# A change to a kernel

A Trainium2 kernel in Tile. Each change is traced through the code before it is run; then its result is given, and at the end why.

## The inputs

From the reference program:

~~~python
D_MODEL = 1024
BATCH = 1
SEQ = 512
DEPTH = 2
CTX_LEN = 256
GRID_W = 64
N_MIXERS = 3
N_MOD = 9
MACARON_WEIGHT = 0.5
D_FF = 256 * ((8 * D_MODEL // 3 + 255) // 256)
NORM_EPS = 1e-6
ROPE_THETA = 10000.0
Q_BLOCK = 128
DA_HEAD_DIM = 64
DA_HEADS = D_MODEL // (2 * DA_HEAD_DIM)
DA_WIDTH = DA_HEADS * 2 * DA_HEAD_DIM
HG_KEY = 128
HG_VAL = 128
HG_HEADS = D_MODEL // HG_VAL
HG_KW = HG_HEADS * HG_KEY
HG_VW = HG_HEADS * HG_VAL
HG_CHUNK = 64
GQA_HEAD_DIM = 128
GQA_Q_HEADS = D_MODEL // GQA_HEAD_DIM
GQA_KV_HEADS = GQA_Q_HEADS // 4
GQA_GROUP = GQA_Q_HEADS // GQA_KV_HEADS
GQA_Q_W = GQA_Q_HEADS * GQA_HEAD_DIM
GQA_KV_W = GQA_KV_HEADS * GQA_HEAD_DIM
N_DA = (DEPTH + N_MIXERS - 1) // N_MIXERS
N_HG = (DEPTH + N_MIXERS - 2) // N_MIXERS
N_GQA = (DEPTH + N_MIXERS - 3) // N_MIXERS
kernel_name = "hybrid_interleaved_dit_block"
_drawn_inputs = setup_inputs
def setup_inputs(seed: int = 0) -> dict:
    key = jax.random.key(seed)
    ks = jax.random.split(key, 24)
    def nrm(k, shape, scale):
        return scale * jax.random.normal(k, shape, jnp.float32)
    def gain(k, shape):
        return 1.0 + 0.02 * jax.random.normal(k, shape, jnp.float32)
    return {
        "x": nrm(ks[0], (BATCH, SEQ, D_MODEL), 1.0),
        "c": nrm(ks[1], (BATCH, D_MODEL), 1.0),
        "ctx": nrm(ks[2], (BATCH, CTX_LEN, D_MODEL), 1.0),
        "c_ctx": nrm(ks[3], (D_MODEL,), 1.0),
        "w_mod": nrm(ks[4], (DEPTH, D_MODEL, N_MOD * D_MODEL), 0.5 * D_MODEL ** -0.5),
        "b_mod": nrm(ks[5], (DEPTH, N_MOD * D_MODEL), 0.01),
        "norm_g": gain(ks[6], (DEPTH, 6, D_MODEL)),
        "ffn_w_in": nrm(ks[7], (DEPTH, 2, D_MODEL, 2 * D_FF), D_MODEL ** -0.5),
        "ffn_w_out": nrm(ks[8], (DEPTH, 2, D_FF, D_MODEL), D_FF ** -0.5),
        "da_w_qkv": nrm(ks[9], (N_DA, D_MODEL, 3 * DA_WIDTH), D_MODEL ** -0.5),
        "da_lambda": nrm(ks[10], (N_DA, 4, DA_HEAD_DIM), 0.1),
        "da_subln": gain(ks[11], (N_DA, 2 * DA_HEAD_DIM)),
        "da_w_o": nrm(ks[12], (N_DA, DA_WIDTH, D_MODEL), DA_WIDTH ** -0.5),
        "hg_w_in": nrm(ks[13], (N_HG, D_MODEL, 3 * HG_KW + 2 * HG_VW), D_MODEL ** -0.5),
        "hg_lower_bound": nrm(ks[14], (2, DEPTH, HG_KW), 0.5),
        "hg_norm": gain(ks[15], (N_HG, HG_VAL)),
        "hg_w_o": nrm(ks[16], (N_HG, HG_VW, D_MODEL), HG_VW ** -0.5),
        "gqa_w_qkv": nrm(ks[17], (N_GQA, D_MODEL, GQA_Q_W + 2 * GQA_KV_W), D_MODEL ** -0.5),
        "gqa_q_norm": gain(ks[18], (N_GQA, GQA_HEAD_DIM)),
        "gqa_k_norm": gain(ks[19], (N_GQA, GQA_HEAD_DIM)),
        "gqa_w_o": nrm(ks[20], (N_GQA, GQA_Q_W, D_MODEL), GQA_Q_W ** -0.5),
    }
def setup_inputs(seed=0):
    import zlib
    import numpy as np
    out = dict(_drawn_inputs(seed))
    spreads = {}
    factors = {'norm_g': 3.425, 'da_subln': 7.79, 'hg_lower_bound': 5.276, 'hg_norm': 8.0}
    for name, (base, spread) in spreads.items():
        noise = np.random.default_rng([zlib.crc32(name.encode()), seed]).standard_normal(out[name].shape)
        drawn = base * np.exp(spread * noise) if base else spread * noise
        out[name] = jnp.asarray(drawn.astype(out[name].dtype))
    for name, factor in factors.items():
        out[name] = (out[name] * factor).astype(out[name].dtype)
    return out
~~~

## The kernel

This version passes the check below. Parts that the changes do not touch are left out, as marked.

~~~python
import bisect
import math
from contextlib import ExitStack
import concourse.bass as bass
import concourse.tile as tile
from concourse import mybir
from concourse._compat import with_exitstack
F32 = mybir.dt.float32
F32R = mybir.dt.float32r
U32 = mybir.dt.uint32
AF = mybir.ActivationFunctionType
ALU = mybir.AluOpType
AX = mybir.AxisListType
PSUM = bass.MemoryType.PSUM
DRAM = bass.MemoryType.DRAM
P = 128
D = 1024
KC = D // P
NLAT = 512
NCTX = 256
NTOK = NLAT + NCTX
LT = NLAT // P
CT = NCTX // P
NT = LT + CT
DFF = 2816
FC = DFF // P
EPS = 1e-6
HEADS = 8
NPAIR = HEADS // 2
LAM_INIT = 0.8 - 0.6 * math.exp(-0.3 * 0)
GROUPS = [(0, 1), (1, 3), (4, 3), (7, 3), (10, 3), (13, 3), (16, 3), (19, 3)]
# ... lines 32 to 57 left out
):
    nc = tc.nc
    ctx.enter_context(tc.manual_schedule())
    def pool(name, bufs=1, space=None, side=None):
        kw = {}
        if space is not None:
            kw["space"] = space
        if side is not None:
            kw["side"] = side
        return tc.tile_pool(name=name, bufs=bufs, reuse_waits="tile", **kw)
    dram = ctx.enter_context(tc.tile_pool(name="dram", bufs=1, space=DRAM))
# ... lines 69 to 71 left out
    sm = ctx.enter_context(pool("sm", 4))
    cur = {}
    def tmp(shape, dtype=F32):
        return cur["tmp"].tile(shape, dtype, tag="tmp", name="tmp")
# ... lines 76 to 78 left out
    def ps_mm(shape):
        return mmp.tile(shape, F32, tag="mm", name="mm")
    def ps_tp(shape):
        return tpp.tile(shape, F32, tag="tp", name="tp")
    def ps_gv(shape):
        return gvp.tile(shape, F32, tag="gv", name="gv")
    x_d = dram.tile([NT, P, D], F32, name="x_d")
    gg_d = [dram.tile([2, D], F32, name=f"gg_d{i}") for i in range(6)]
    on_d = [[dram.tile([P, NTOK], F32, name=f"on_d{l}_{h}") for h in range(HEADS)] for l in range(2)]
    st_d = {
        (p, w): dram.tile([2, 2, 4, 32, NTOK], F32, name=f"st_d{p}{w}") for p in range(NPAIR) for w in "qk"
    }
    ident = per.tile([P, P], F32, name="ident")
    ones = per.tile([P, 1], F32, name="ones")
    epsc = per.tile([P, 1], F32, name="epsc")
    halfc = per.tile([P, 1], F32, name="halfc")
    cs = per.tile([P, KC, 32], F32, name="cs")
    bm = per.tile([P, 2, 9, KC], F32, name="bm")
    ng = per.tile([P, 2, 6, KC], F32, name="ng")
    modF = per.tile([P, 2, 9, KC, 2], F32, name="modF")
    Af = per.tile([P, 6, KC, 2], F32, name="Af")
    GGf = per.tile([P, 6, 2, KC], F32, name="GGf")
    craw = sm.tile([P, KC, 2], F32, name="craw", bufs=1)
# ... lines 102 to 107 left out
    class Jobs:
        def __init__(self):
            self.jobs = []
            self.pos = {}
            self.loaded = 0
            self.done = 0
            self.raws = {}
            self.res = {}
            self.limit = 0
            self.load_limit = 1 << 30
            self.gates = {}
            self.open = {True}
            self.units = []
        def add(self, key, src, shape, use, gate=None, unit=False):
            self.pos[key] = len(self.jobs)
            if gate is not None:
                self.gates[len(self.jobs)] = gate
            if unit:
                self.units.append(len(self.jobs))
            self.jobs.append((key, src, shape, use))
        def load_to(self, n):
            while self.loaded < min(n, len(self.jobs), self.load_limit):
                key, src, shape, _ = self.jobs[self.loaded]
                r = rawp.tile(shape, F32, tag="raw", name="raw")
                nc.sync.dma_start(out=r, in_=src)
                self.raws[self.loaded] = r
                self.loaded += 1
        def upto(self, n):
            n = min(n, self.limit, len(self.jobs))
            while self.done < n and self.gates.get(self.done, True) in self.open:
                self.load_to(self.done + 1)
                key, _, _, use = self.jobs[self.done]
                self.res[key] = use(self.raws.pop(self.done))
                self.done += 1
                self.load_to(self.done + 3)
        def look(self, key, ahead):
            j = bisect.bisect_right(self.units, self.pos[key]) + ahead - 1
            self.upto(self.units[min(j, len(self.units) - 1)] + 1)
        def need(self, key, ahead=0):
            self.upto(self.pos[key] + 1)
            if ahead:
                self.look(key, ahead)
            return self.res.pop(key)
    J = Jobs()
    def split(dst_hi, dst_lo, src):
        nc.scalar.copy(out=dst_hi, in_=src)
        nc.vector.tensor_tensor(out=dst_lo, in0=src, in1=dst_hi.bitcast(F32), op=ALU.subtract)
    def conv_unit(raw):
        n = raw.shape
        hl = hlp.tile([P, 2] + list(n[1:]), F32R, tag="hl", name="hl")
        split(hl[:, 0], hl[:, 1], raw)
        return hl
    def conv_wo(raw):
        hl = cur["wo"].tile([P, 2, D], F32R, tag="wo", name="wo")
        split(hl[:, 0], hl[:, 1], raw)
        return hl
    def conv_on(l, h):
        def use(raw):
            n = NTOK if l == 0 else NLAT
            o = cur["oT"][:, h] if h < 6 else cur["fp"].tile([P, 2, NTOK], F32R, tag="a", name="oa", bufs=3)
            split(o[:, 0, :n], o[:, 1, :n], raw)
            return o
        return use
    class Mods:
        def __init__(self):
            self.steps = iter(())
            self.left = 0
            self.pend = []
            self.loaded = []
        def start(self, parts, rings):
            self.parts = list(parts)
            self.todo = [(l, part, k) for (l, part) in parts for k in range(KC)]
            self.rings = rings
            self.ri = 0
            self.loaded = []
            self.left = len(parts) * (KC + 3)
            self.steps = self.run()
            for _ in rings:
                self.load()
        def load(self):
            if self.todo:
                l, part, k = self.todo.pop(0)
                pl, tag = self.rings[self.ri % len(self.rings)]
                self.ri += 1
                r = pl.tile([P, D], F32, tag=tag, name="mw", bufs={"mr": 2, "a": 3, "wo": 3}[tag])
                nc.sync.dma_start(out=r, in_=w_mod[l, k * P:(k + 1) * P, part * D:(part + 1) * D])
                self.loaded.append(r)
        def run(self):
            for (l, part) in self.parts:
# ... lines 197 to 232 left out
                if kind == 2:
                    nc.tensor.transpose(g[0:16, 0:128], GGf[:, si].rearrange("p m c -> p (m c)"), ident)
                    gt = sm.tile([16, P], F32, tag="gt", name="gt", bufs=1)
                    nc.vector.tensor_copy(gt, g[0:16, 0:128])
                    nc.gpsimd.dma_start(out=gg_d[si].rearrange("m (c p) -> (m c) p", p=P), in_=gt)
                yield
        def step(self, n=1):
            for _ in range(n):
                if self.left:
                    next(self.steps, None)
                    self.left -= 1
        def pace(self, slots):
            self.step(-(-self.left // max(slots, 1)))
    M = Mods()
    def load_gg(si):
        g = []
        for m in range(2):
            g.append(cur["mr"].tile([P, D], F32, tag="mr", name="gg"))
            nc.gpsimd.dma_start(out=g[m], in_=gg_d[si][m:m + 1, :].to_broadcast([P, D]))
        return g
    def rstd_of(src, n=1024.0):
        junk = tmp([P, D])
        ms = sm.tile([P, 1], F32, tag="ms", name="ms")
        nc.scalar.activation(out=junk, in_=src, func=AF.Square, scale=1.0 / math.sqrt(n), accum_out=ms)
        r = sm.tile([P, 1], F32, tag="rs", name="rs")
        nc.gpsimd.tensor_tensor(out=r, in0=ms, in1=epsc, op=ALU.add)
        nc.gpsimd.tensor_tensor(out=r, in0=r, in1=halfc, op=ALU.pow)
        return r
    class Ticker:
        def __init__(self):
            self.gen = None
            self.acc = 0.0
            self.every = 1.0
        def __call__(self, cost):
            self.acc += cost
            while self.acc >= self.every:
                self.acc -= self.every
                if self.gen is not None:
                    next(self.gen, None)
        def finish(self):
            if self.gen is not None:
                for _ in self.gen:
                    pass
            self.gen = None
    class Events:
        def __init__(self, events):
            self.events = sorted(events, key=lambda e: e[0])
            self.n = 0
        def __call__(self, cost=None):
            self.n += 1
            while self.events and (cost is None or self.events[0][0] <= self.n):
                self.events.pop(0)[1]()
    class Boundary:
        def __init__(self, si, y, xt, gg, nxt, nt, last=False, spill=False):
            self.si, self.y, self.xt, self.gg, self.nxt, self.nt = si, y, xt, gg, nxt, nt
            self.last, self.spill = last, spill
            self.r = {}
            self.r2 = {}
            self.hT = None
            self.units = 0
            self.rest = {}
        def stage_a(self, t):
            self.r[t] = rstd_of(self.y[:, t])
        def stage_b(self, t):
            y = self.y
            nc.vector.scalar_tensor_tensor(
                out=y[:, t], in0=y[:, t], scalar=self.r[t], in1=self.gg[0 if t < LT else 1], op0=ALU.mult, op1=ALU.mult)
            eng = nc.vector if t == self.nt - 1 else nc.gpsimd
            eng.tensor_tensor(out=self.xt[:, t], in0=self.xt[:, t], in1=y[:, t], op=ALU.add)
        def stage_n(self, t):
            xt = self.xt
            if self.last:
                nc.sync.dma_start(out=out[t * P:(t + 1) * P, :], in_=xt[:, t])
                return
            self.r2[t] = rstd_of(xt[:, t])
            if self.spill:
                nc.scalar.dma_start(out=x_d[t], in_=xt[:, t])
        def stage_c(self, t):
            if not self.last:
                nc.scalar.activation(out=self.y[:, t], in_=self.xt[:, t], func=AF.Copy, scale=self.r2[t])
# ... lines 313 to 367 left out
        def stream(self, mm):
            self.advance(2)
            self.flush(-1)
            for j in range(2 * self.nt):
                self.advance(j + 3)
                mm(j // 4, (2 * (j % 4), 2 * (j % 4) + 1))
                self.flush(j)
        def flush(self, j):
            for f, t in self.rest.get(j, ()):
                f(t)
    def new_hT():
        return per.tile([P, KC, 2, NTOK], F32R, tag="hT", name="hT")
    PASSES = ((0, 0), (0, 1), (1, 0))
    def mm_k(ps_ap, w, mv, k, nk=KC):
        for i, (a, b) in enumerate(PASSES):
            nc.tensor.matmul(
                out=ps_ap, lhsT=w[a], rhs=mv[b],
                start=(k == 0 and i == 0), stop=(k == nk - 1 and i == 2))
    def proj(w, hT, pt, a, b, tick=None):
        for k in range(KC):
            mm_k(pt, (w[:, 0, k], w[:, 1, k]), (hT[:, k, 0, a:b], hT[:, k, 1, a:b]), k)
            if tick:
                tick(3 * (b - a) / 2400.0)
    limits = {}
    def unit_src(ap, k=KC):
        return ap.rearrange("p (k f) -> p k f", k=k)
    def add_ffn(l, i):
        for c in range(FC):
            for gu in range(2):
                J.add(("w", l, i, c, gu), unit_src(w_in[l, i, c, gu]), [P, KC, P], conv_unit, unit=True)
            J.add(("wo", l, i, c), w_out[l, i, c * P:(c + 1) * P, :], [P, D], conv_wo,
                  gate=(l, i, [c0 for c0, n in GROUPS if c0 <= c < c0 + n][0]))
        limits["ffn", l, i] = len(J.jobs) + 3
# ... lines 401 to 407 left out
    def add_o(l, tag, wsrc):
        for h in range(HEADS):
            if h == 6:
                limits[tag + "o"] = len(J.jobs)
            n = NTOK if l == 0 else NLAT
            J.add((tag + "on", h), on_d[l][h][:, :n], [P, n], conv_on(l, h))
            J.add((tag + "wo", h), wsrc[h * P:(h + 1) * P, :], [P, D], conv_unit if h < 6 else conv_wo, unit=h < 6)
# ... lines 415 to 428 left out
    add_ffn(1, 1)
    def out_tile(t, aT, wos, y, firstg, tick=None, small=False):
        n = len(aT)
        po = None if small else ps_mm([P, D])
# ... lines 433 to 452 left out
    def ffn(l, i, fp, xt, B0, nt, nxt, mods, last=False, spill=False):
# ... lines 454 to 459 left out
        slots = 2 * FC - 8
        J.open.add((l, i, 0))
        for gi, (c0, gn) in enumerate(GROUPS):
            aT = []
            wos = []
            for c in range(c0, c0 + gn):
# ... lines 466 to 471 left out
                    def part(w, ps, b, ks):
                        sl = slice(256 * b, 256 * b + 256)
                        for k in ks:
                            mm_k(ps[:, sl], (w[:, 0, k], w[:, 1, k]), (B0.hT[:, k, 0, sl], B0.hT[:, k, 1, sl]), k)
                    late = []
                    def mm(b, ks):
                        part(wg, pg, b, ks)
                        if late:
                            part(wu, pu, *late.pop())
                        late.append((b, ks))
                        if b == 1 and ks[0] == 0 and mods:
                            M.start(mods, [(cur["mr"], "mr")] * 2)
                        if b == nt // 2 - 1 and ks[0] == 4:
                            J.look(("w", l, i, c, 1), 1)
# ... lines 486 to 515 left out
                a = fp.tile([P, 2, NTOK], F32R, tag="a", name="a", bufs=3)
# ... lines 517 to 524 left out
        B = Boundary(si, y, xt, gg, nxt, nt, last, spill)
        B.tail(lambda t, T: out_tile(t, aT, wos, y, False, T))
        return B
    def open_ffn(st, i):
        cur["tmp"] = st.enter_context(pool(f"tmp{i}", 3))
        cur["mr"] = st.enter_context(pool(f"mr{i}", 2))
        cur["wo"] = st.enter_context(pool(f"wo{i}", 3))
        cur["fp"] = st.enter_context(pool(f"ffn{i}"))
        return cur["fp"]
    def y_tile():
        return cur["y"].tile([P, NT, D], F32, tag="y", name="y")
    with ExitStack() as st:
# ... lines 537 to 539 left out
        xt = fp.tile([P, NT, D], F32, tag="x", name="xt")
        B0 = Boundary(None, y0, xt, None, 0, NT)
        def load_x(t):
            src = x[t * P:(t + 1) * P, :] if t < LT else xc[(t - LT) * P:(t - LT + 1) * P, :]
            nc.sync.dma_start(out=xt[:, t], in_=src)
# ... lines 545 to 558 left out
        N_, C_ = B0.stage_n, B0.stage_c
        B0.rest = {2: [(N_, 4), (N_, 5)], 3: [(C_, 4), (C_, 5)]}
        B = ffn(0, 0, fp, xt, B0, NT, 1, [(0, q) for q in range(2, 8)], spill=True)
        first = (ps_mm([P, D]), ps_mm([P, D]))
        wu = [J.need(("dqk", 0, 0, ab)) for ab in range(2)]
        def part(ab, b, ks):
            sl = slice(256 * b, 256 * b + 256)
            for k in ks:
                mm_k(first[ab][:, sl], (wu[ab][:, 0, k], wu[ab][:, 1, k]), (B.hT[:, k, 0, sl], B.hT[:, k, 1, sl]), k)
        late = []
        def mm_first(b, ks):
            part(0, b, ks)
            if late:
                part(1, *late.pop())
            late.append((b, ks))
# ... lines 574 to 576 left out
    def o_groups(tag, groups, ykey, nt, tick):
        y = cur[ykey]
        for gi, hs in enumerate(groups):
            aT = []
            wos = []
            for h in hs:
                aT.append(J.need((tag + "on", h)))
                tick(1.0)
                wos.append(J.need((tag + "wo", h)))
                tick(1.0)
            for t in range(nt):
                out_tile(t, aT, wos, y, gi == 0, tick, True)
    lamN = per.tile([P, 1], F32, name="lamN")
    sub8 = per.tile([P, 1], F32, name="sub8")
    lbv = per.tile([P, 2, HEADS], F32, name="lbv")
    oml = per.tile([P, 2, HEADS], F32, name="oml")
    hgn = per.tile([P, 1], F32, name="hgn")
    y_st = ExitStack()
    with ExitStack() as st:
        dp = st.enter_context(pool("da"))
        pst = ExitStack()
        pp = pst.enter_context(pool("dproj"))
        J.limit = limits["da"]
        J.load_limit = limits["do"]
        CSt = pp.tile([P, 2, NLAT], F32, name="CSt")
        nc.sync.dma_start(out=CSt, in_=rope_cs)
        lp = pp.tile([P, 4, 64], F32, tag="rt", name="lp", bufs=3)
        nc.sync.dma_start(out=lp, in_=da_lam.to_broadcast([P, 256]).rearrange("p (a b) -> p a b", a=4))
        nc.sync.dma_start(out=sub8, in_=da_sub)
        nc.sync.dma_start(out=hgn, in_=hg_ng)
        lb = pp.tile([P, 2, 2, HEADS], F32, tag="rt", name="lb", bufs=3)
        nc.sync.dma_start(out=lb, in_=hg_lb)
        lq = sm.tile([P, 2, 64], F32, tag="gt", name="lq", bufs=1)
        lv = lp.rearrange("p (a two) b -> p a two b", two=2)
        nc.vector.tensor_tensor(out=lq, in0=lv[:, :, 0], in1=lv[:, :, 1], op=ALU.mult)
        ls = sm.tile([P, 2], F32, tag="ls", name="ls", bufs=1)
        nc.vector.reduce_sum(out=ls, in_=lq, axis=AX.X)
        le = sm.tile([P, 2], F32, tag="le", name="le", bufs=1)
# ... lines 615 to 618 left out
        lm = sm.tile([P, 2, HEADS], F32, tag="lm", name="lm", bufs=1)
# ... lines 620 to 624 left out
        nc.vector.reciprocal(out=lm, in_=lm)
        for dd in range(2):
            nc.vector.tensor_tensor(out=lb[:, :, dd], in0=lb[:, :, dd], in1=lm, op=ALU.mult)
        nc.vector.tensor_tensor(out=lbv, in0=lb[:, :, 0], in1=lb[:, :, 1], op=ALU.add)
        nc.vector.tensor_tensor(out=lbv, in0=lbv, in1=lb[:, :, 0], op=ALU.subtract)
        nc.vector.tensor_scalar(out=oml, in0=lbv, scalar1=-1.0, scalar2=1.0, op0=ALU.mult, op1=ALU.add)
        stk = {}
        def load_stack(p, j):
            kst = dp.tile([P, NTOK], F32R, tag="kst", name="kst", bufs=3)
            qst = dp.tile([P, 2, NTOK], F32R, tag="qst", name="qst", bufs=3)
            nc.sync.dma_start(out=kst.bitcast(F32), in_=st_d[p, "k"][:, :, j].rearrange("v a i t -> (v a) i t"))
            for v in range(2):
                for dup in range(2):
                    nc.sync.dma_start(out=qst[64 * dup:64 * dup + 64, v].bitcast(F32), in_=st_d[p, "q"][v, :, j])
            stk[p, j] = (kst, qst)
        def attn(p, vh):
            items = [(hh, t) for hh in range(2) for t in range(NT)]
            state = {}
            aTs = {}
            def scores_softmax(hh, t):
                n = NTOK if t < LT else NCTX
                pts = []
                sums = sm.tile([P, 2], F32, tag="sums", name="sums")
                for m in range(2):
                    kst, qst = stk[p, 2 * hh + m]
                    sc = ps_mm([P, D])
                    for v in range(2):
                        lhs = qst[:, v, t * P:(t + 1) * P]
                        if t < LT:
                            nc.tensor.matmul(out=sc[:, 0:NLAT], lhsT=lhs, rhs=kst[:, 0:NLAT], start=(v == 0), stop=(v == 1))
                        nc.tensor.matmul(out=sc[:, n - NCTX:n], lhsT=lhs, rhs=kst[:, NLAT:NTOK], start=(v == 0), stop=(v == 1))
                    mx = sm.tile([P, 1], F32, tag="mx", name="mx")
                    nc.vector.reduce_max(out=mx, in_=sc[:, :n], axis=AX.X)
                    nm = sm.tile([P, 1], F32, tag="nm", name="nm")
                    nc.vector.tensor_scalar(out=nm, in0=mx, scalar1=-0.125, scalar2=None, op0=ALU.mult)
                    pt = dp.tile([P, NTOK], F32, tag="pt", name="pt", bufs=4)
                    nc.scalar.activation(out=pt[:, :n], in_=sc[:, :n], func=AF.Exp, scale=0.125, bias=nm,
                                         accum_out=sums[:, m:m + 1])
                    pts.append(pt)
                state[hh, t] = (pts, sums, n)
            def combine(hh, t):
                pts, sums, n = state[hh, t]
                rc = sm.tile([P, 2], F32, tag="rc", name="rc")
                nc.vector.reciprocal(out=rc, in_=sums)
                c1 = sm.tile([P, 1], F32, tag="c1", name="c1")
                nc.vector.tensor_tensor(out=c1, in0=rc[:, 1:2], in1=lamN, op=ALU.mult)
                nc.vector.tensor_scalar(out=pts[0][:, :n], in0=pts[0][:, :n], scalar1=rc[:, 0:1], scalar2=None, op0=ALU.mult)
                nc.vector.scalar_tensor_tensor(
                    out=pts[0][:, :n], in0=pts[1][:, :n], scalar=c1, in1=pts[0][:, :n], op0=ALU.mult, op1=ALU.add)
            def transp(hh, t):
                pts, _, n = state.pop((hh, t))
                nk = n // P
                if t % 2 == 0:
                    aTs[hh, t // 2] = dp.tile([P, NT, 2, 256], F32R, tag="aT", name="aT", bufs=2)
                aT = aTs[hh, t // 2]
                c = (t % 2) * P
                step = 3 if nk == NT else 2
                for k0 in range(0, nk, step):
                    tp = ps_tp([P, step, P])
                    for kk in range(step):
                        nc.tensor.transpose(tp[:, kk], pts[0][:, (k0 + kk) * P:(k0 + kk + 1) * P], ident)
                    split(aT[:, k0:k0 + step, 0, c:c + P], aT[:, k0:k0 + step, 1, c:c + P], tp)
            ofs = {}
            def av(hh, b):
                aT = aTs.pop((hh, b))
                ot = ps_gv([P, 512])
                ks = list(range(NT)) if b < 2 else [LT, LT + 1]
                for n_, kk in enumerate(ks):
                    for i_, (u, v) in enumerate(PASSES):
                        nc.tensor.matmul(
                            out=ot[:, 0:256], lhsT=vh[hh][:, kk, u], rhs=aT[:, n_, v],
                            start=(n_ == 0 and i_ == 0), stop=(n_ == len(ks) - 1 and i_ == 2))
                if b == 0:
                    ofs[hh] = dp.tile([P, NTOK], F32, tag="of", name="of", bufs=2)
                nc.scalar.copy(out=ofs[hh][:, b * 256:b * 256 + 256], in_=ot[:, 0:256])
            def finish(hh):
                of = ofs.pop(hh)
                r = sm.tile([P, NT], F32, tag="r2", name="r2", bufs=2)
                for (j0, j1) in ((0, LT), (LT, NT)):
                    sq = dp.tile([P, NLAT], F32, tag="sq", name="sq", bufs=1)
                    nc.scalar.activation(out=sq[:, 0:(j1 - j0) * P], in_=of[:, j0 * P:j1 * P], func=AF.Square)
                    yield
                    ot = ps_gv([P, 512])
                    for j in range(j1 - j0):
                        nc.tensor.matmul(out=ot[:, j:j + 1], lhsT=sq[:, j * P:(j + 1) * P], rhs=ones, start=True, stop=True)
                    nc.vector.tensor_scalar(out=r[:, j0:j1], in0=ot[:, 0:j1 - j0], scalar1=1.0 / P, scalar2=EPS,
                                            op0=ALU.mult, op1=ALU.add)
                nc.gpsimd.tensor_tensor(out=r, in0=r, in1=halfc.to_broadcast([P, NT]), op=ALU.pow)
                yield
                for (j0, j1) in ((0, LT), (LT, NT)):
                    ot = ps_gv([P, 512])
                    for j in range(j0, j1):
                        nc.tensor.matmul(out=ot[:, (j - j0) * P:(j - j0 + 1) * P], lhsT=r[:, j:j + 1].to_broadcast([P, P]),
                                         rhs=ident, start=True, stop=True)
                    nc.vector.scalar_tensor_tensor(
                        out=of[:, j0 * P:j1 * P], in0=of[:, j0 * P:j1 * P], scalar=sub8, in1=ot[:, 0:(j1 - j0) * P],
                        op0=ALU.mult, op1=ALU.mult)
                    yield
                nc.sync.dma_start(out=on_d[0][2 * p + hh], in_=of)
# ... lines 724 to 726 left out
            def work():
                if fin and next(fin[0], 1) == 1:
                    fin.pop(0)
            for idx in range(n + 2):
                if 1 <= idx <= n:
                    combine(*items[idx - 1])
                if idx >= 2:
                    h1, t1 = items[idx - 2]
                    transp(h1, t1)
                if idx < n:
                    hh, t = items[idx]
                    scores_softmax(hh, t)
                    if t == NT - 1 and hh == 0:
                        load_stack(p, 3)
                yield
                if avs:
                    h2, b2 = avs.pop()
                    av(h2, b2)
                    if b2 == 2:
                        fin.append(finish(h2))
                else:
                    work()
                if idx >= 2 and t1 % 2 == 1:
                    avs.append((h1, t1 // 2))
                yield
            h2, b2 = avs.pop()
            av(h2, b2)
            fin.append(finish(h2))
# ... lines 755 to 757 left out
        T = Ticker()
        for p in range(NPAIR):
            T.every = 47.0 / 33
            for wi, w in enumerate("qk"):
                ab_t = pp.tile([P, 2, NTOK], F32, tag="ab", name="ab_t")
                for ab in range(2):
                    if p == 0 and wi == 0:
                        nc.scalar.copy(out=ab_t[:, ab], in_=first[ab][:, 0:NTOK])
                        continue
                    u = J.need(("dqk", p, wi, ab), 2)
                    for (a0, a1) in ((0, NLAT), (NLAT, NTOK)):
                        pl = ps_tp([P, 512])
                        proj(u, hT, pl[:, 0:a1 - a0], a0, a1, T)
                        nc.scalar.copy(out=ab_t[:, ab, a0:a1], in_=pl[:, 0:a1 - a0])
                hl = pp.tile([P, 2, 2, NTOK], F32R, tag="qkhl", name="qkhl")
                for ab in range(2):
                    t1 = pp.tile([P, NLAT], F32, tag="rt", name="t1", bufs=3)
                    t2 = pp.tile([P, NLAT], F32, tag="rt", name="t2", bufs=3)
                    nc.gpsimd.tensor_tensor(out=t2, in0=ab_t[:, 1, 0:NLAT], in1=CSt[:, 1 - ab], op=ALU.mult)
                    nc.vector.tensor_tensor(out=t1, in0=ab_t[:, 0, 0:NLAT], in1=CSt[:, ab], op=ALU.mult)
                    nc.vector.tensor_tensor(out=t1, in0=t1, in1=t2, op=ALU.subtract if ab == 0 else ALU.add)
                    split(hl[:, 0, ab, 0:NLAT], hl[:, 1, ab, 0:NLAT], t1)
                split(hl[:, 0, :, NLAT:], hl[:, 1, :, NLAT:], ab_t[:, :, NLAT:])
                for v in range(2):
                    for ab in range(2):
                        nc.sync.dma_start(out=st_d[p, w][v, ab].rearrange("j i t -> (j i) t"),
                                            in_=hl[:, v, ab].bitcast(F32))
            vh = [dp.tile([P, NT, 2, P], F32R, tag="vh", name="vh", bufs=3) for _ in range(2)]
            wv = [J.need(("dv", p, 0), 1), J.need(("dv", p, 1), 1)]
            for t2_ in range(NT // 2):
# ... lines 788 to 796 left out
                for hh in range(2):
                    sl = slice(2 * t2_, 2 * t2_ + 2)
                    split(vh[hh][:, sl, 0], vh[hh][:, sl, 1], pv[:, :, hh * P:(hh + 1) * P])
            T.finish()
            for j in range(3):
                load_stack(p, j)
# ... lines 803 to 809 left out
        T.every = 50.0 / 34
        o_groups("d", [(0, 1, 2), (3, 4, 5)], "yo", NT, T)
        T.finish()
    def mixer_tail(l, tag, si, nt, nxt, fp, xp):
        for t in range(nt):
            nc.gpsimd.dma_start(out=xp[:, t], in_=x_d[t])
        gg = load_gg(si)
        J.load_limit = 1 << 30
        J.limit = limits[("da", "hg")[l] + "o2"]
        aT = [J.need((tag + "on", h)) for h in (6, 7)]
        wos = [J.need((tag + "wo", h)) for h in (6, 7)]
        B = Boundary(si, cur["yo"], xp, gg, nxt, nt)
        J.upto(J.limit)
        B.tail(lambda t, T: out_tile(t, aT, wos, cur["yo"], False, T))
        return B
    with ExitStack() as st:
        fp = open_ffn(st, 1)
        xp = fp.tile([P, NT, D], F32, tag="x", name="xp")
        B = mixer_tail(0, "d", 1, NT, 2, fp, xp)
        J.limit = limits["ffn", 0, 1]
        B = ffn(0, 1, fp, xp, B, NT, 3, [(0, 8)] + [(1, q) for q in range(0, 3)])
        J.limit = limits["ffn", 1, 0]
        B = ffn(1, 0, fp, xp, B, NT, 4, [(1, q) for q in range(3, 9)], spill=True)
        vfirst = (ps_mm([P, 4, 256]), ps_mm([P, 4, 256]))
        wv = [J.need(("hi", 0, 0)), J.need(("hi", 0, 1))]
        def part(j, b, ks):
            t = 2 * b + j
            for k in ks:
                mm_k(vfirst[j][:, b], (B.hT[:, k, 0, t * P:(t + 1) * P], B.hT[:, k, 1, t * P:(t + 1) * P]),
                     (wv[k // 4][:, 0, k % 4], wv[k // 4][:, 1, k % 4]), k)
# ... lines 840 to 844 left out
    with ExitStack() as st:
# ... lines 846 to 848 left out
        mk = hp.tile([P, 7, P], U32, name="mk")
        nc.sync.dma_start(out=mk, in_=lmask)
        def blk(ap, L):
            return ap.rearrange("p (n two l) -> p n two l", two=2, l=L)
        def scan(h, F, Kt, qv, gs, v2):
            hh = h % 2
            Qt = hp.tile([P, 2, NLAT], F32, tag="Qt", name="Qt", bufs=1)
            kd = hp.tile([P, NLAT], F32, tag="kd", name="kd", bufs=1)
# ... lines 857 to 859 left out
            att = hp.tile([P, NT, NLAT], F32, tag="att", name="att", bufs=1)
            diag = att.rearrange("p s t -> p (s t)")[:, 0:LT * (NLAT + P)].rearrange("p (i w) -> p i w", i=LT)[:, :, 0:P]
            packs = {}
            def pack(lev):
                L = 1 << (lev - 1)
                Kp = hp.tile([P, NLAT], F32, tag="Kp", name="Kp", bufs=2)
                Qp = hp.tile([P, NLAT], F32, tag="Qp", name="Qp", bufs=2)
                for d in range(2):
                    nc.scalar.copy(out=blk(Kp, L)[:, :, d], in_=blk(Kt[:, d, 0:NLAT], L)[:, :, d])
                    nc.scalar.copy(out=blk(Qp, L)[:, :, 1 - d], in_=blk(Qt[:, d], L)[:, :, 1 - d])
                packs[lev] = (Kp, Qp)
# ... lines 871 to 877 left out
            T = F
            for lev in range(1, 11):
                L = 1 << (lev - 1)
# ... lines 881 to 909 left out
                if lev < 10:
# ... lines 911 to 922 left out
                    if lev <= 8:
                        nb = NTOK // (2 * L)
                        Tn = hp.tile([P, 2, nb], F32, tag=f"T{lev % 2}", name="Tn", bufs=1)
                        Tv = T.rearrange("p d (n two) -> p d n two", two=2)
                        nc.vector.tensor_tensor(out=Tn, in0=Tv[:, :, :, 0], in1=Tv[:, :, :, 1], op=ALU.mult)
                        T = Tn
# ... lines 929 to 935 left out
            of = hp.tile([P, NLAT], F32, tag="of", name="of", bufs=1)
            nc.scalar.copy(out=of, in_=ot)
            sq = hp.tile([P, NLAT], F32, tag="sq", name="sq", bufs=1)
# ... lines 939 to 943 left out
            r = sm.tile([P, LT], F32, tag="r4", name="r4")
# ... lines 945 to 955 left out
        T = Ticker()
        v2 = None
        for h in range(HEADS):
            T.every = (33.0 + (15 if h % 2 == 0 else 0)) / 16
            if h % 2 == 0:
                v2n = hp.tile([P, NT, 256], F32, tag="v2", name="v2", bufs=2)
# ... lines 962 to 977 left out
            F = hp.tile([P, 2, NTOK], F32, tag="F", name="F", bufs=2)
            Kt = hp.tile([P, 2, NTOK], F32, tag="Kt", name="Kt", bufs=2)
            qv = hp.tile([P, NLAT], F32, tag="qv", name="qv", bufs=2)
            gs = hp.tile([P, NLAT], F32, tag="gs", name="gs", bufs=2)
# ... lines 982 to 1006 left out
        T.every = 2.0
        o_groups("h", [(0, 1, 2), (3, 4, 5)], "yo", LT, T)
        T.finish()
    with ExitStack() as st:
        fp = open_ffn(st, 2)
        xp = fp.tile([P, NT, D], F32, tag="x", name="xp")
        B = mixer_tail(1, "h", 4, LT, 5, fp, xp)
        J.limit = limits["ffn", 1, 1]
        ffn(1, 1, fp, xp, B, LT, None, [], last=True)
    y_st.close()
def _layout(inputs):
# ... lines 1018 to 1045 left out
    col = np.tile(np.arange(64, dtype=np.float32), NLAT // 64)
    ang = np.concatenate([r[:, None] * inv, col[:, None] * inv], axis=-1).astype(np.float32)
    co = np.tile(np.cos(ang.astype(np.float64)).astype(np.float32).T, (4, 1))
    si = np.tile(np.sin(ang.astype(np.float64)).astype(np.float32).T, (4, 1))
# ... lines 1050 to 1055 left out
        axis=1)
    return {k: np.ascontiguousarray(v) for k, v in a.items()}
_INS = ["x", "xc", "cT", "w_mod", "bmT", "ngT", "w_in", "w_out", "da_qk", "da_v", "da_lam", "da_sub", "da_wo",
        "hg_w", "hg_i", "hg_lb", "hg_ng", "hg_wo", "rope_cs", "eye", "lmask"]
def kernel(**inputs):
# ... lines 1061 to 1068 left out
    for name in _INS:
        arr = lay[name]
        arrays[f"in_{name}_dram"] = arr
        args.append(nc.dram_tensor(f"in_{name}_dram", arr.shape, _mybir.dt.from_np(arr.dtype), kind="ExternalInput").ap())
    o = nc.dram_tensor("out_0_dram", (NLAT, D), _mybir.dt.from_np(_np.dtype("float32")), kind="ExternalOutput").ap()
# ... lines 1074 to 1078 left out
~~~

## The check

Each version is built for the chip and then run in the instruction-level simulator with its race detector on. The run must end, and the outputs must be finite and agree with the reference within bounds. A version can fail by a data race, a semaphore race, a deadlock, NaN or inf, wrong values, a read of memory that it has not written, or a refusal by the build. The simulator fills memory that was never written with NaN and refuses most reads of bytes that still belong to an earlier tile. Tile gives a tile its slot at its first write; tiles of one tag take their slots in the order in which the code first writes them, while other ready work may be reordered; a deadlock over slots is found when the kernel is built. The race detector takes semaphore waits and drains, with what follows from them, as order. Queue order serves between TensorE's matmuls and transposes, except in the row-tile case below; on another engine it does not order a compute instruction's write after an earlier compute instruction's read, whatever the distance. It also counts as data races, when nothing orders them, two engines on one PSUM bank and 32-partition quadrant, reads included; two matmuls from different row tiles of one tiling mode into one bank and quadrant; and two Pool instructions in which different Q7 cores both read or both write the same 16 partitions, the cores being counted from each operand's start partition. A wait on an engine's compute instruction covers its earlier compute instructions. Most reads of SBUF or PSUM bytes last written under another tensor's name are refused, padding included.

## Change 1, to the kernel above

~~~diff
--- before.py
+++ after.py
@@ -263,13 +263,22 @@
             self.gen = None
             self.acc = 0.0
             self.every = 1.0
+            self.now = 0.0
+            self.due = []
+        def later(self, delay, fn):
+            self.due.append((self.now + delay, fn))
         def __call__(self, cost):
+            self.now += cost
+            while self.due and self.due[0][0] <= self.now:
+                self.due.pop(0)[1]()
             self.acc += cost
             while self.acc >= self.every:
                 self.acc -= self.every
                 if self.gen is not None:
                     next(self.gen, None)
         def finish(self):
+            while self.due:
+                self.due.pop(0)[1]()
             if self.gen is not None:
                 for _ in self.gen:
                     pass
@@ -600,11 +609,11 @@
         J.load_limit = limits["do"]
         CSt = pp.tile([P, 2, NLAT], F32, name="CSt")
         nc.sync.dma_start(out=CSt, in_=rope_cs)
-        lp = pp.tile([P, 4, 64], F32, tag="rt", name="lp", bufs=3)
+        lp = pp.tile([P, 4, 64], F32, tag="rt", name="lp", bufs=2)
         nc.sync.dma_start(out=lp, in_=da_lam.to_broadcast([P, 256]).rearrange("p (a b) -> p a b", a=4))
         nc.sync.dma_start(out=sub8, in_=da_sub)
         nc.sync.dma_start(out=hgn, in_=hg_ng)
-        lb = pp.tile([P, 2, 2, HEADS], F32, tag="rt", name="lb", bufs=3)
+        lb = pp.tile([P, 2, 2, HEADS], F32, tag="rt", name="lb", bufs=2)
         nc.sync.dma_start(out=lb, in_=hg_lb)
         lq = sm.tile([P, 2, 64], F32, tag="gt", name="lq", bufs=1)
         lv = lp.rearrange("p (a two) b -> p a two b", two=2)
@@ -629,46 +638,60 @@
         nc.vector.tensor_tensor(out=lbv, in0=lbv, in1=lb[:, :, 0], op=ALU.subtract)
         nc.vector.tensor_scalar(out=oml, in0=lbv, scalar1=-1.0, scalar2=1.0, op0=ALU.mult, op1=ALU.add)
         stk = {}
-        def load_stack(p, j):
-            kst = dp.tile([P, NTOK], F32R, tag="kst", name="kst", bufs=3)
-            qst = dp.tile([P, 2, NTOK], F32R, tag="qst", name="qst", bufs=3)
-            nc.sync.dma_start(out=kst.bitcast(F32), in_=st_d[p, "k"][:, :, j].rearrange("v a i t -> (v a) i t"))
+        def load_stack(p, hh):
+            st_ = dp.tile([P, 5, NTOK], F32R, tag="stk", name="stk", bufs=2)
+            q, k = st_d[p, "q"], st_d[p, "k"]
+            def ld(p0, n, c, src):
+                nc.sync.dma_start(out=st_[p0:p0 + n, c].bitcast(F32), in_=src)
+            j = 2 * hh
+            ld(0, 128, 0, q[:, :, j].rearrange("v a i t -> (v a) i t"))
+            for m in range(2):
+                for dup in range(2):
+                    ld(64 * dup, 64, 2 + m, k[0, :, j + m])
+                ld(64 * m, 64, 4, k[1, :, j + m])
             for v in range(2):
-                for dup in range(2):
-                    nc.sync.dma_start(out=qst[64 * dup:64 * dup + 64, v].bitcast(F32), in_=st_d[p, "q"][v, :, j])
-            stk[p, j] = (kst, qst)
+                ld(64 - 64 * v, 64, 1, q[v, :, j + 1])
+            stk[p, hh] = st_
         def attn(p, vh):
             items = [(hh, t) for hh in range(2) for t in range(NT)]
             state = {}
             aTs = {}
-            def scores_softmax(hh, t):
+            s0s = {}
+            def scores_softmax(hh, t, between):
                 n = NTOK if t < LT else NCTX
+                st_ = stk[p, hh]
+                if t == 0:
+                    s0s[hh] = sm.tile([P, NT], F32, tag="s0", name="s0", bufs=3)
+                s1 = sm.tile([P, 1], F32, tag="s1", name="s1")
+                nms, scs = [], []
+                for m in range(2):
+                    sc = ps_mm([P, D])
+                    r0 = 64 * m
+                    for i in range(2):
+                        lhs = st_[:, m, t * P:(t + 1) * P] if i == 0 else st_[r0:r0 + 64, m, t * P:(t + 1) * P]
+                        rhs = st_[:, 2 + m] if i == 0 else st_[r0:r0 + 64, 4]
+                        if t < LT:
+                            nc.tensor.matmul(out=sc[:, 0:NLAT], lhsT=lhs, rhs=rhs[:, 0:NLAT], start=(i == 0), stop=(i == 1))
+                        nc.tensor.matmul(out=sc[:, n - NCTX:n], lhsT=lhs, rhs=rhs[:, NLAT:NTOK], start=(i == 0), stop=(i == 1))
+                    nm = sm.tile([P, 1], F32, tag="nm", name="nm")
+                    nc.vector.tensor_reduce(out=nm, in_=sc[:, :n], axis=AX.X, op=ALU.max, negate=True)
+                    nms.append(nm)
+                    scs.append(sc)
+                lo = between()
                 pts = []
-                sums = sm.tile([P, 2], F32, tag="sums", name="sums")
                 for m in range(2):
-                    kst, qst = stk[p, 2 * hh + m]
-                    sc = ps_mm([P, D])
-                    for v in range(2):
-                        lhs = qst[:, v, t * P:(t + 1) * P]
-                        if t < LT:
-                            nc.tensor.matmul(out=sc[:, 0:NLAT], lhsT=lhs, rhs=kst[:, 0:NLAT], start=(v == 0), stop=(v == 1))
-                        nc.tensor.matmul(out=sc[:, n - NCTX:n], lhsT=lhs, rhs=kst[:, NLAT:NTOK], start=(v == 0), stop=(v == 1))
-                    mx = sm.tile([P, 1], F32, tag="mx", name="mx")
-                    nc.vector.reduce_max(out=mx, in_=sc[:, :n], axis=AX.X)
-                    nm = sm.tile([P, 1], F32, tag="nm", name="nm")
-                    nc.vector.tensor_scalar(out=nm, in0=mx, scalar1=-0.125, scalar2=None, op0=ALU.mult)
                     pt = dp.tile([P, NTOK], F32, tag="pt", name="pt", bufs=4)
-                    nc.scalar.activation(out=pt[:, :n], in_=sc[:, :n], func=AF.Exp, scale=0.125, bias=nm,
-                                         accum_out=sums[:, m:m + 1])
+                    nc.scalar.activation(out=pt[:, :n], in_=scs[m][:, :n], func=AF.Exp, bias=nms[m],
+                                         accum_out=s0s[hh][:, t:t + 1] if m == 0 else s1)
                     pts.append(pt)
-                state[hh, t] = (pts, sums, n)
+                lo()
+                state[hh, t] = (pts, s1, n)
             def combine(hh, t):
-                pts, sums, n = state[hh, t]
-                rc = sm.tile([P, 2], F32, tag="rc", name="rc")
-                nc.vector.reciprocal(out=rc, in_=sums)
+                pts, s1, n = state[hh, t]
+                rc = sm.tile([P, 1], F32, tag="rc", name="rc")
+                nc.vector.reciprocal(out=rc, in_=s1)
                 c1 = sm.tile([P, 1], F32, tag="c1", name="c1")
-                nc.vector.tensor_tensor(out=c1, in0=rc[:, 1:2], in1=lamN, op=ALU.mult)
-                nc.vector.tensor_scalar(out=pts[0][:, :n], in0=pts[0][:, :n], scalar1=rc[:, 0:1], scalar2=None, op0=ALU.mult)
+                nc.vector.scalar_tensor_tensor(out=c1, in0=rc, scalar=s0s[hh][:, t:t + 1], in1=lamN, op0=ALU.mult, op1=ALU.mult)
                 nc.vector.scalar_tensor_tensor(
                     out=pts[0][:, :n], in0=pts[1][:, :n], scalar=c1, in1=pts[0][:, :n], op0=ALU.mult, op1=ALU.add)
             def transp(hh, t):
@@ -679,11 +702,18 @@
                 aT = aTs[hh, t // 2]
                 c = (t % 2) * P
                 step = 3 if nk == NT else 2
+                parts = []
                 for k0 in range(0, nk, step):
                     tp = ps_tp([P, step, P])
                     for kk in range(step):
                         nc.tensor.transpose(tp[:, kk], pts[0][:, (k0 + kk) * P:(k0 + kk + 1) * P], ident)
-                    split(aT[:, k0:k0 + step, 0, c:c + P], aT[:, k0:k0 + step, 1, c:c + P], tp)
+                    hi = aT[:, k0:k0 + step, 0, c:c + P]
+                    nc.scalar.copy(out=hi, in_=tp)
+                    parts.append((aT[:, k0:k0 + step, 1, c:c + P], tp, hi.bitcast(F32)))
+                def lo():
+                    for o, i0, i1 in parts:
+                        nc.vector.tensor_tensor(out=o, in0=i0, in1=i1, op=ALU.subtract)
+                return lo
             ofs = {}
             def av(hh, b):
                 aT = aTs.pop((hh, b))
@@ -699,16 +729,19 @@
                 nc.scalar.copy(out=ofs[hh][:, b * 256:b * 256 + 256], in_=ot[:, 0:256])
             def finish(hh):
                 of = ofs.pop(hh)
+                s0 = s0s.pop(hh)
                 r = sm.tile([P, NT], F32, tag="r2", name="r2", bufs=2)
-                for (j0, j1) in ((0, LT), (LT, NT)):
-                    sq = dp.tile([P, NLAT], F32, tag="sq", name="sq", bufs=1)
-                    nc.scalar.activation(out=sq[:, 0:(j1 - j0) * P], in_=of[:, j0 * P:j1 * P], func=AF.Square)
+                e = sm.tile([P, NT], F32, tag="e2", name="e2", bufs=2)
+                nc.vector.scalar_tensor_tensor(out=e, in0=s0, scalar=EPS, in1=s0, op0=ALU.mult, op1=ALU.mult)
+                for (j0, j1) in ((0, 2), (2, 4), (4, 6)):
+                    sq = dp.tile([P, 256], F32, tag="sq", name="sq", bufs=1)
+                    nc.scalar.activation(out=sq, in_=of[:, j0 * P:j1 * P], func=AF.Square)
                     yield
                     ot = ps_gv([P, 512])
                     for j in range(j1 - j0):
                         nc.tensor.matmul(out=ot[:, j:j + 1], lhsT=sq[:, j * P:(j + 1) * P], rhs=ones, start=True, stop=True)
-                    nc.vector.tensor_scalar(out=r[:, j0:j1], in0=ot[:, 0:j1 - j0], scalar1=1.0 / P, scalar2=EPS,
-                                            op0=ALU.mult, op1=ALU.add)
+                    nc.vector.scalar_tensor_tensor(out=r[:, j0:j1], in0=ot[:, 0:j1 - j0], scalar=1.0 / P, in1=e[:, j0:j1],
+                                                   op0=ALU.mult, op1=ALU.add)
                 nc.gpsimd.tensor_tensor(out=r, in0=r, in1=halfc.to_broadcast([P, NT]), op=ALU.pow)
                 yield
                 for (j0, j1) in ((0, LT), (LT, NT)):
@@ -727,18 +760,18 @@
             def work():
                 if fin and next(fin[0], 1) == 1:
                     fin.pop(0)
-            for idx in range(n + 2):
-                if 1 <= idx <= n:
-                    combine(*items[idx - 1])
-                if idx >= 2:
-                    h1, t1 = items[idx - 2]
-                    transp(h1, t1)
+            load_stack(p, 1)
+            for idx in range(n + 1):
+                h1, t1 = items[idx - 1]
+                def between():
+                    return transp(h1, t1) if idx else (lambda: None)
                 if idx < n:
-                    hh, t = items[idx]
-                    scores_softmax(hh, t)
-                    if t == NT - 1 and hh == 0:
-                        load_stack(p, 3)
+                    scores_softmax(*items[idx], between)
+                else:
+                    between()()
                 yield
+                if idx < n:
+                    combine(*items[idx])
                 if avs:
                     h2, b2 = avs.pop()
                     av(h2, b2)
@@ -746,7 +779,7 @@
                         fin.append(finish(h2))
                 else:
                     work()
-                if idx >= 2 and t1 % 2 == 1:
+                if idx and t1 % 2 == 1:
                     avs.append((h1, t1 // 2))
                 yield
             h2, b2 = avs.pop()
@@ -757,31 +790,44 @@
                 work()
         T = Ticker()
         for p in range(NPAIR):
-            T.every = 47.0 / 33
+            T.every = 47.0 / 32
             for wi, w in enumerate("qk"):
                 ab_t = pp.tile([P, 2, NTOK], F32, tag="ab", name="ab_t")
+                qs = 0.125 if w == "q" else 1.0
                 for ab in range(2):
                     if p == 0 and wi == 0:
-                        nc.scalar.copy(out=ab_t[:, ab], in_=first[ab][:, 0:NTOK])
+                        nc.scalar.activation(out=ab_t[:, ab], in_=first[ab][:, 0:NTOK], func=AF.Copy, scale=qs)
                         continue
                     u = J.need(("dqk", p, wi, ab), 2)
                     for (a0, a1) in ((0, NLAT), (NLAT, NTOK)):
                         pl = ps_tp([P, 512])
                         proj(u, hT, pl[:, 0:a1 - a0], a0, a1, T)
-                        nc.scalar.copy(out=ab_t[:, ab, a0:a1], in_=pl[:, 0:a1 - a0])
+                        nc.scalar.activation(out=ab_t[:, ab, a0:a1], in_=pl[:, 0:a1 - a0], func=AF.Copy, scale=qs)
                 hl = pp.tile([P, 2, 2, NTOK], F32R, tag="qkhl", name="qkhl")
-                for ab in range(2):
-                    t1 = pp.tile([P, NLAT], F32, tag="rt", name="t1", bufs=3)
-                    t2 = pp.tile([P, NLAT], F32, tag="rt", name="t2", bufs=3)
+                def rotated(ab, t1, hl=hl):
+                    split(hl[:, 0, ab, 0:NLAT], hl[:, 1, ab, 0:NLAT], t1)
+                def stored(ab_t=ab_t, hl=hl, w=w, p=p):
+                    split(hl[:, 0, :, NLAT:], hl[:, 1, :, NLAT:], ab_t[:, :, NLAT:])
+                    nc.sync.dma_start(out=st_d[p, w].rearrange("v a j i t -> (j i) (v a) t"),
+                                      in_=hl.rearrange("p v a t -> p (v a) t").bitcast(F32))
+                    if w == "k":
+                        load_stack(p, 0)
+                def rotate(ab, ab_t=ab_t):
+                    t1 = pp.tile([P, NLAT], F32, tag="rt", name="t1", bufs=2)
+                    t2 = pp.tile([P, NLAT], F32, tag="rt", name="t2", bufs=2)
+                    nc.gpsimd.tensor_tensor(out=t1, in0=ab_t[:, 0, 0:NLAT], in1=CSt[:, ab], op=ALU.mult)
                     nc.gpsimd.tensor_tensor(out=t2, in0=ab_t[:, 1, 0:NLAT], in1=CSt[:, 1 - ab], op=ALU.mult)
-                    nc.vector.tensor_tensor(out=t1, in0=ab_t[:, 0, 0:NLAT], in1=CSt[:, ab], op=ALU.mult)
-                    nc.vector.tensor_tensor(out=t1, in0=t1, in1=t2, op=ALU.subtract if ab == 0 else ALU.add)
-                    split(hl[:, 0, ab, 0:NLAT], hl[:, 1, ab, 0:NLAT], t1)
-                split(hl[:, 0, :, NLAT:], hl[:, 1, :, NLAT:], ab_t[:, :, NLAT:])
-                for v in range(2):
-                    for ab in range(2):
-                        nc.sync.dma_start(out=st_d[p, w][v, ab].rearrange("j i t -> (j i) t"),
-                                            in_=hl[:, v, ab].bitcast(F32))
+                    nc.gpsimd.tensor_tensor(out=t1, in0=t1, in1=t2, op=ALU.subtract if ab == 0 else ALU.add)
+                    return t1
+                def first_half(t1, hl=hl, rotate=rotate, rotated=rotated):
+                    rotated(0, t1, hl)
+                    t1 = rotate(1)
+                    def second_half(hl=hl, rotated=rotated, stored=stored):
+                        rotated(1, t1, hl)
+                        stored()
+                    T.later(3.0, second_half)
+                t1 = rotate(0)
+                T.later(2.5, lambda t1=t1, f=first_half: f(t1))
             vh = [dp.tile([P, NT, 2, P], F32R, tag="vh", name="vh", bufs=3) for _ in range(2)]
             wv = [J.need(("dv", p, 0), 1), J.need(("dv", p, 1), 1)]
             for t2_ in range(NT // 2):
@@ -798,8 +844,6 @@
                     sl = slice(2 * t2_, 2 * t2_ + 2)
                     split(vh[hh][:, sl, 0], vh[hh][:, sl, 1], pv[:, :, hh * P:(hh + 1) * P])
             T.finish()
-            for j in range(3):
-                load_stack(p, j)
             T.gen = attn(p, vh)
         pst.close()
         cur["y"] = y_st.enter_context(pool("y1", 1, side="right"))
~~~

### Trace

1. The diff, hunk by hunk.
- `Ticker` gains `now`, `due` and `later`; `finish` drains `due` first.
- `lp` and `lb`: tag "rt" goes from 3 slots to 2.
- `load_stack`: "kst" and "qst" become one tag "stk", `[P, 5, NTOK]`, 2 slots.
- `scores_softmax`: K=128 and K=64 matmuls, `between`, negated max, and new tags "s0" and "s1".
- `combine`: head 0 stays unnormalised.
- `transp`: subtractions move into `lo`, so "tp" tiles live longer.
- `finish`: tag "e2", three chunks of 256.
- `attn` loop: one item less of lag; `load_stack(p, 1)` comes first.
- q/k projection: q scaled by 0.125, rotation on Pool and deferred through `T.later`, one store DMA. `load_stack(p, 0)` moves into `stored`.

2. SBUF. Old stacks: 3*3072 + 3*6144 = 27648 bytes. New: 2*15360 = 30720, so +3072. "rt" gives back 2048 and "sq" 1024, so the net is 0. In `sm`, "s0", "s1" and "e2" roughly replace "sums" and "mx". Growth is negligible.

3. Do the stacks pair the right halves? Column 0 holds q hi on partitions 0-63 and q lo on 64-127 for j. Column 1, by `ld(64 - 64 * v, 64, 1, q[v, :, j + 1])`, holds lo on 0-63 and hi on 64-127. Columns 2 and 3 hold k hi twice. Column 4 holds k lo of j+m at 64m. For m=0, i=0 gives (hi+lo)*k hi, and i=1 on rows 0-63 gives q hi*k lo. For m=1, rows 64-127 hold q hi and k lo of j+1. Both are right; only lo*lo is dropped, which is tiny.

4. Do row tiles collide? The K=64 matmuls of m=0 and m=1 use row tiles 0 and 64, but each m has its own `ps_mm` tile, and two live tiles do not share a bank. Inside one tile the other writer is a full K=128 matmul, which is not another row tile of the same mode. With n=768 the two outputs start at columns 0 and 512, which are separate banks. No conflict follows.

5. Softmax algebra. `c1` is lamN*s0/s1, so the output is s0 times the wanted one. `e` = EPS*s0*s0, so the RMS rescaling removes s0 exactly. q carries 0.125, and `bias=nms[m]` is the negated max. Each `accum_out` column t of `s0` is written before `combine` reads it, and `finish` reads all six after the last `combine` of that head. The in0 from PSUM with `e` from SBUF is one PSUM input, which is legal on VectorE.

6. Store DMA. `"v a j i t -> (j i) (v a) t"`: j and i merge to 128 rows and v and a merge to 4, matching `hl` viewed as `p (v a) t`. The bytes go where the four old DMAs put them. q is stored before k's `stored` calls `load_stack(p, 0)`.

7. "stk" with 2 slots. Is (p,0) first written only after the last coded read of (p-1,0)? One projection of 768 tokens costs 8*3*768/2400 = 7.68, so k ends at 30.72. `load_stack(p, 0)` runs near 36.3. At 47/32 = 1.469 per step that is about step 24 of `attn(p-1)`. Item 5, the last of hh=0, is scored at step 11. (p,1) is loaded at the first step of `attn(p)`, after `T.finish()`. That order closes it.

8. "rt" with 2 slots. `rotate(0)` takes both. `rotate(1)` is coded after `rotated(0, t1, hl)`, the last read of the old t1, and t2 was read earlier by Pool. q's second half runs before k's `rotate(0)` at 15.36. "qkhl", one slot: k's `hl` is first written in k's `first_half`, after q's `stored`. Both close.

9. "ab". `pp` is `pool("dproj")` with bufs=1, and `pp.tile([P, 2, NTOK], F32, tag="ab", name="ab_t")` gives no count: one slot. Formerly every read of q's `ab_t` was coded before k's first write. Now `stored` reads it late. Does it come before k's first write? Take p=0, w="q": `first` is copied with no tick, now=0, `rotate(0)` runs, and `first_half` is due at 2.5.
- k, ab=0, chunk 0..512: each tick is 3*512/2400 = 0.64. The values are 0.64, 1.28, 1.92, 2.56. At 2.56 `first_half` runs and sets `second_half` due at 5.56.
- The chunk ends at 5.12, so `second_half` has not run.
- Next coded is `nc.scalar.activation(out=ab_t[:, ab, a0:a1], ...)`, the first write of k's `ab_t`.
- Chunk 512..768: ticks of 0.32 give 5.44, 5.76. At 5.76 `second_half` runs, and `stored` does `split(hl[:, 0, :, NLAT:], hl[:, 1, :, NLAT:], ab_t[:, :, NLAT:])` on q's tile.

10. What that order costs. k's activation on ScalarE needs the only "ab" slot. The slot is released after q's last reader, and that reader is `nc.scalar.copy` in `split`, coded later on the same ScalarE queue. ScalarE is strict FIFO, and the kernel runs under `tc.manual_schedule()`, whose name says that code order is kept. The activation waits for a copy standing behind it. Only a scheduler that moved the copy ahead as ready work would escape. The same shape returns for later q-to-k steps, with ticks shifted only by rounding.

11. A second place: "tp". `proj` holds a `ps_tp` tile open while `T` ticks, and a tick may run `transp`. For nk=6 that writes two more tp tiles, both kept until `lo()`. Previously each was split at once. Three tiles can be live. `mm` takes at least 4 banks, so tp and gv share the other 4. The tp count is in unprinted lines: with 3 it holds. Not decided by the printed code.

12. Same-engine and cross-engine order. Pool's t1 and t2 products and their subtraction in place get Tile's semaphores. "pt" with 4 slots: the item before last has been transposed by `between()` before two more are written, so it holds.

13. Weighing. Algebra, layouts, the stack slots and row tiles hold. The fault met first is the single "ab" slot: k's first write is coded at 5.12 and q's last read at 5.76, both on ScalarE. It is met on p=0 when slots are assigned, so a slot deadlock at build is expected, with the "tp" count a possible second. The remaining doubt is whether the scheduler may lift the later copy over the blocked write.

Verdict before the run: it deadlocks (chance of passing: 27 in 100).

### Result

The version deadlocked.

~~~text
DeadlockException: Deadlock detected!
Tile ab_t_4759 (needed by I-4802, InstActivation from kernel.py::805) is waiting for a slot of tag 'ab' of pool 'dproj' (bufs=1); all of that tag's slots are held by ab_t_4750.
Tile tp_4865 (needed by I-4866, InstMatmult from kernel.py::392) is waiting for a slot of tag 'tp' (without tag= or offset=, a tile's tag is its name) of pool 'ps_tp' (bufs=3); all of that tag's slots are held by tp_4770, tp_4803, tp_4839.
If the tiles on a line above must be live at the same time, raise bufs= for their tag or give some of them another tag.
  line 1118, in kernel: with _tile.TileContext(nc) as tc:
~~~

## Trying a fix

Steps 9 and 10 found it: I-4802 is k's activation wanting ab_t_4759, while ab_t_4750 is q's tile, kept by the late context split in `stored`. The three "tp" tiles likely wait behind that blocked activation. The context split must precede k's write.

~~~diff
--- before.py
+++ after.py
@@ -805,8 +805,8 @@
                         nc.scalar.activation(out=ab_t[:, ab, a0:a1], in_=pl[:, 0:a1 - a0], func=AF.Copy, scale=qs)
                 hl = pp.tile([P, 2, 2, NTOK], F32R, tag="qkhl", name="qkhl")
+                split(hl[:, 0, :, NLAT:], hl[:, 1, :, NLAT:], ab_t[:, :, NLAT:])
                 def rotated(ab, t1, hl=hl):
                     split(hl[:, 0, ab, 0:NLAT], hl[:, 1, ab, 0:NLAT], t1)
-                def stored(ab_t=ab_t, hl=hl, w=w, p=p):
-                    split(hl[:, 0, :, NLAT:], hl[:, 1, :, NLAT:], ab_t[:, :, NLAT:])
+                def stored(hl=hl, w=w, p=p):
                     nc.sync.dma_start(out=st_d[p, w].rearrange("v a j i t -> (j i) (v a) t"),
                                       in_=hl.rearrange("p v a t -> p (v a) t").bitcast(F32))
~~~

q's last "ab" read becomes `rotate(1)` at 2.56, before k's first write at 5.12. k's "qkhl" write moves to 15.36, still after q's store at 5.76; `T.finish()` separates pairs. No bytes are added. The remaining risk is "tp": one open projection plus two transposes fill its 3 slots exactly, and left-out lines may hold another tile during a tick. Chance of passing: 80 in 100.

The patched version passed the check.

The pass confirms that coding the context split before k's first "ab" write cures the fault, on the simulator only, since the patched version was not run on a chip. It also bears out that three "tp" slots suffice. The forecast's times belong to p=0; at later pairs they shift. Given up is the delay of the context split, whose copy and subtraction now follow the projection directly; `rotate(1)`, the splits of the rotated halves and the store stay deferred.

## Why change 1 failed

The deciding rule is the given one: a tile takes its slot at its first write, and tiles of one tag are first written in code order. With one slot, the next tile's first write therefore waits for every read of the earlier tile, so no such read may depend on that write or, where code order is kept, stand behind it on the same engine. The old kernel did this by reading `ab_t` fully, context columns included, before the next projection began.

On a chip. The build stops while the instructions are being ordered, so no program exists and nothing reaches a chip.

The trace in hindsight. The verdict was right. Step 9 decided it, by timing 5.12 against 5.76; step 10 gave the queue cycle.

Step 1 slips twice. It calls the rotation "deferred through `T.later`", but `rotate(0)` is coded at once; and it says "head 0 stays unnormalised", where `pts[0]` is the first map of each head. Step 10 says falsely of "q's last reader" that "that reader is `nc.scalar.copy` in `split`". `split` reads `src` again in `nc.vector.tensor_tensor`, which is the last reader; it needs the copy's output, so the cycle stands. Step 13 repeats the slip where it puts "q's last read at 5.76" on ScalarE.

Step 11 left the "tp" count open, since it is unprinted. The message gives bufs=3, which covers the three live tiles counted there, and the patched version keeps that delayed `lo()`. Step 7's "near 36.3" rested partly on left-out ticks of the v projection. Step 10 read code order from the name `tc.manual_schedule()`, a guess the result supports.

To carry over. When reads of a tile are deferred by a cost counter, add up the ticks to the coded first write of the tile that takes the same slot next. A read coded after that write deadlocks if it depends on the write or is kept behind it on the same engine; coding the read before the write avoids this.
